# A change to a kernel

A Trainium2 kernel in raw Bass. Each change is traced through the code before it is run; then its result is given, and at the end why.

## The inputs

From the reference program:

~~~python
D_MODEL = 1024
BATCH = 1
SEQ = 256
DEPTH = 1
CHUNK = 64
PLE_DIM = 256
EPS = 1e-6
D_SGU = 1024
SGU_BLOCK = 128
SGU_HEADS = 8
SGU_HEAD_DIM = D_SGU // SGU_HEADS
D_CONV = 1024
CONV_WIDTH = 31
D_POOL = 1024
POOL_WINDOWS = (2, 4, 8, 16)
POOL_GROUPS = len(POOL_WINDOWS)
POOL_GROUP_DIM = D_POOL // POOL_GROUPS
N_BRANCH = 3
D_IN = 2 * D_SGU + 2 * D_CONV + D_POOL + N_BRANCH * D_MODEL
SPLITS = (2 * D_SGU, 2 * D_SGU + 2 * D_CONV, 2 * D_SGU + 2 * D_CONV + D_POOL)
D_FF = -(-8 * D_MODEL // (3 * 256)) * 256
HEAD_DIM = 64
N_HEADS_DIL = 8
N_HEADS_SB = 8
D_DIL = N_HEADS_DIL * HEAD_DIM
D_SB = N_HEADS_SB * HEAD_DIM
D_MIX = D_DIL + D_SB
DILATION_PATTERNS = ((128, 1), (512, 4), (2048, 16))
SB_BLOCK = 128
N_GROUPS = 4
EXPERTS_PER_GROUP = 8
N_EXPERTS = N_GROUPS * EXPERTS_PER_GROUP
TOP_K = 2
D_FF_EXPERT = D_MODEL // 2
MOE_BLOCK = 128
NORM_EPS = 1e-6
_drawn_inputs = setup_inputs
def setup_inputs(seed=0):
    out = dict(first_inputs(seed))
    for name, value in second_inputs(seed + 1).items():
        if name != "x":
            out[name + "_2"] = value
    return out
def setup_inputs(seed=0):
    import zlib
    import numpy as np
    out = dict(_drawn_inputs(seed))
    spreads = {}
    factors = {'g_sgu_v': 3.193,
     'b_sgu_v': 8.0,
     'b_dw': 3.369,
     'b_conv_ln': 6.66,
     'b_ada_2': 3.798,
     'g_mix_2': 8.0,
     'g_dil_out_2': 8.0,
     'g_sb_out_2': 8.0,
     'g_ffn_2': 8.0,
     'g_final_2': 2.873}
    for name, (base, spread) in spreads.items():
        noise = np.random.default_rng([zlib.crc32(name.encode()), seed]).standard_normal(out[name].shape)
        drawn = base * np.exp(spread * noise) if base else spread * noise
        out[name] = __import__('jax').numpy.asarray(drawn.astype(out[name].dtype))
    for name, factor in factors.items():
        out[name] = (out[name] * factor).astype(out[name].dtype)
    return out
~~~

## The kernel

This version passes the check below. Parts that the changes do not touch are left out, as marked.

~~~python
from contextlib import ExitStack
import numpy as np
import concourse.bass as bass
from concourse import mybir
F32 = mybir.dt.float32
F32R = mybir.dt.float32r
I32 = mybir.dt.int32
ALU = mybir.AluOpType
ACTF = mybir.ActivationFunctionType
AX = mybir.AxisListType.X
T = 256
D = 1024
NFF = 22
NE = 32
EPS = 1e-6
# ... lines 16 to 20 left out
def constants():
# ... lines 22 to 30 left out
    put("eps", np.full((128, 1), EPS))
# ... lines 32 to 37 left out
    put("mean", np.full((128, 128), 1.0 / D))
# ... lines 39 to 51 left out
    def wait_ge(self, sem, value):
        if value > self.seen.get(id(sem), 0):
            self.eng.wait_ge(sem, value)
            self.seen[id(sem)] = value
    def up(self, sem):
        n = self.count[id(sem)] = self.count.get(id(sem), 0) + 1
        self.latest = sem, n
        return sem
# ... lines 60 to 75 left out
def stream_plan():
    units, first = [], {}
    def plan(stage, name, half, r=slice(None), c=slice(None)):
        first.setdefault(stage, len(units))
        units.append(Unit(lambda I: I[name][0].reshape(-1, I[name].shape[-1])[r, c], half))
    def whole(stage, name, a):
        plan(stage, name, by_columns, c=slice(a, a + 256))
    def rows_of(stage, name, a, n):
        for j in range(n):
            for i in range(2):
                plan(stage, name, by_rows, slice(512 * i, 512 * i + 512), slice(a + 512 * j, a + 512 * j + 512))
# ... lines 87 to 102 left out
    def ada_unit():
        j, half = ADA_ORDER[len(ada) // 2], len(ada) % 2
        ada.append(len(units))
        plan("ada", "w_ada_2", None, slice(512 * half, 512 * half + 512), slice(512 * j, 512 * j + 512))
# ... lines 107 to 120 left out
    for c in range(11):
# ... lines 122 to 124 left out
        plan("wide", "w_ffn_out", by_rows, r=slice(256 * c, 256 * c + 256))
# ... lines 126 to 147 left out
           ("w_dw", 248), ("b_ada_2", 40))
N_COL = sum(n for _, n in COLUMNS)
EXPERT_WEIGHTS = []
for _x in range(NE + 1):
    if _x < NE:
# ... lines 153 to 158 stand in the diff
            return ctx.enter_context(nc.semaphore(name))
        ps = [ctx.enter_context(nc.psum_tensor(f"ps{i}", [128, 512], F32)) for i in range(8)]
        base = (nc.sbuf_base + 31) // 32 * 32
        def at(name, off, n, dt=F32, parts=128):
            assert base + 4 * (off + n) <= nc.sbuf_usable_end, (name, off, n)
            return nc.alloc_sbuf_tensor_at(name, [parts, n], dt, offset=base + 4 * off)[:, :]
        O_X, O_RAW, O_SPL, O_XA, O_XB, O_AR = 3456, 5504, 13696, 25984, 30080, 34176
        TOP = 53208
# ... lines 167 to 173 left out
        before, upto = c_("before"), c_("upto")
# ... lines 175 to 205 left out
        ADA = ar(0, 6144)
# ... lines 207 to 220 left out
        GATE = ADA[:, 5120:6144]
# ... lines 222 to 240 left out
        RING = ([at(f"ring{n}", TOP - 4096 - 4096 * n, 4096) for n in range(2)] +
                [at("ring2", O_RAW, 4096), at("ring3", O_XB, 4096), at("ring4", O_RAW + 4096, 4096)])
        for n in (1, 2, 3):
            RING.append(at(f"ring{n + 4}", O_SPL + 4096 * (w_out_units[n].n % NSP), 4096))
        RING.append(at("ring8", O_XA, 4096))
        SLOT = [r[:, 2048 * i:2048 * i + 2048] for r in RING for i in range(2)]
# ... lines 247 to 259 left out
        SE = [ar(512 + 256 * n, 256) for n in range(2)]
        SWT = [ar(6144 + 256 * n, 256) for n in range(2)]
        HS = [ar(6656 + 256 * n, 256) for n in range(2)]
        HE = [ar(10240 + 128 * n, 128) for n in range(2)]
        YP = [ar(8192 + 1024 * n, 1024) for n in range(2)]
# ... lines 265 to 271 stand in the diff
            NR += n
        def col(name, k):
            a = row_at[name][0] + k
            return COL[:, a:a + 1]
        def tap(k, c):
# ... lines 277 to 299 left out
        so4, so, soe = small(4), small(2), small(2)
# ... lines 301 to 303 left out
        d_ws, d_gmp, d_ada, d_gfp, d_p, d_wr, d_gfi, d_out = (sem(n) for n in (
            "d_ws", "d_gmp", "d_ada", "d_gfp", "d_p", "d_wr", "d_gfi", "d_out"))
# ... lines 306 to 313 left out
        (n_mm, tile0_mm, wsum_mm, mix_mm, mean_mm, pool_mm, wide_mm, xt_mm, mc_mm, mr_mm, sb_mm,
         sbs_mm, sv_mm, di_mm, dt_mm, dv_mm, os_mm, xo_mm, cb_mm, ss_mm, rt_mm, hn_mm, rk_mm, ov_mm, xg_mm, gu_mm,
         turn_mm, down_mm, y0_mm, y_mm) = (
            sem(n) for n in (
            "n_mm tile0_mm wsum_mm mix_mm mean_mm pool_mm wide_mm xt_mm mc_mm mr_mm sb_mm sbs_mm sv_mm "
            "di_mm dt_mm dv_mm os_mm xo_mm cb_mm ss_mm rt_mm hn_mm rk_mm ov_mm xg_mm gu_mm turn_mm down_mm y0_mm y_mm "
            ).split())
        (warm_ok, nsq_ok, dg_ok, v_ok, sig_ok, vs_ok, u_ok, z_ok, g_ok, sq_ok, crs_ok, silu_ok, vnorm_ok, ple_ok, post_ok,
         cond_ok, ffa_ok, pg_ok, hfa_ok, qkv_ok, mr_ok, sbe_ok, die_ok, osq_ok, hs_ok,
         rs_ok, hn_ok, ex_ok, xga_ok, hsa_ok, fin_ok) = (
            sem(n) for n in (
            "warm_ok nsq_ok dg_ok v_ok sig_ok vs_ok u_ok z_ok g_ok sq_ok crs_ok silu_ok vnorm_ok ple_ok post_ok cond_ok "
            "ffa_ok pg_ok hfa_ok qkv_ok mr_ok sbe_ok die_ok osq_ok hs_ok rs_ok hn_ok ex_ok xga_ok "
            "hsa_ok fin_ok "
            ).split())
        (blank_ok, rv_ok, vst_ok, vn_ok, glu_ok, tap_ok, cs_ok, wst_ok, tab_ok, mix_ok, pools_ok, cc_ok, cn_ok,
         bra_ok, brc_ok, brb_ok, az_ok, ada_ok, ffm_ok, mc_ok, pg2_ok, hf_ok, sbm_ok, sbw_ok, dim_ok, lt_ok,
         od_ok, ors_ok, xo_ok, cw_ok, sqa_ok, rsv_ok, route_ok, rk_ok, wl_ok, se_ok, sw_ok, xgv_ok, hsm_ok, he_ok,
         swt_ok, ypv_ok, so_ok) = (
# ... lines 333 to 335 left out
            "cw_ok sqa_ok rsv_ok route_ok rk_ok wl_ok se_ok sw_ok xgv_ok hsm_ok he_ok swt_ok ypv_ok so_ok "
            ).split())
        zero_ok = sem("zero_ok")
        bank_of, taken = {}, {}
# ... lines 340 to 354 left out
        for s, entry in enumerate(EXPERT_WEIGHTS):
            per_slot[place(s)] += 16
            slot_landed[entry] = per_slot[place(s)]
        def slot_of(entry):
            return place(EXPERT_WEIGHTS.index(entry))
        def tensor(e):
# ... lines 361 to 363 left out
            def bank(name):
                i = turn_at[0]
                while i in held:
                    i = (i + 1) % 8
                turn_at[0] = (i + 1) % 8
                bank_of[name] = i
                return i
            def claim(b):
                for s, n in free[b]:
                    w.wait_ge(s, n)
            def norm_tile(bb, n, tt, dg):
                w.wait_ge(dg_ok, 2 * n + tt + 1)
                for k in range(8):
                    o = (k % 2) * 256 + tt * 128
                    claim(bb[k // 2])
# ... lines 379 to 388 left out
            def fm_unit(v, name, xT, ready):
                u = units[v]
                H, L = k8(SPH[u.n % NSP]), k8(SPLO[u.n % NSP])
                b = bank(name)
                claim(b)
                for h in range(2):
                    c = slice(h * 128, h * 128 + 128)
# ... lines 396 to 403 left out
            def tm_part(stage, n, outs, xT, ready, tiles, done):
                u, i = units[first[stage] + n], n % 2
                H, L = k4(SPH[u.n % NSP]), k4(SPLO[u.n % NSP])
                for h in range(2):
                    w.wait_ge(lo_ok, 2 * u.n + h + 1)
                    for tt in tiles:
                        c = slice(tt * 128, tt * 128 + 128)
# ... lines 411 to 419 left out
            def tm_block(stage, j, xT, ready, part=(0, 1)):
                if 0 in part:
                    bb = [bank((stage, j, tt)) for tt in range(2)]
                    for b in bb:
                        claim(b)
# ... lines 425 to 428 left out
            def token_major(stage, xT, ready):
                bb = [bank((stage, j)) for j in range(4)]
                for b in bb:
                    claim(b)
# ... lines 433 to 438 left out
            def wide(v, bb, xT, start, stop, tiles=(0, 1)):
                u = units[v]
                H, L = k2(SPH[u.n % NSP]), k2(SPLO[u.n % NSP])
                for k in range(2):
                    w.wait_ge(lo_ok, 2 * u.n + k + 1)
                    for j in range(2 * tiles[0], 2 * tiles[-1] + 2):
                        cc, cn = slice((j // 2) * 128, (j // 2) * 128 + 128), slice((j % 2) * 512, (j % 2) * 512 + 512)
                        claim(bb[j])
# ... lines 447 to 452 left out
            def channel_mean(name, src):
                b = bank(name)
                claim(b)
                e.matmul(ps[b][:, 0:256], mean, src, start=True, stop=True).then_inc(w.up(mean_mm), 1)
                return b
            cb = bank("conv")
            held.add(cb)
            bb = [bank(("norm1", n)) for n in range(4)]
# ... lines 461 to 473 left out
            def wst_sums():
                w.wait_ge(wst_ok, 1)
                for i in range(2):
                    b = bank(("wsum", i))
                    claim(b)
# ... lines 479 to 481 left out
            def mix(i):
                b = bank(("mix", i))
                claim(b)
# ... lines 485 to 684 left out
            def sb_sums(g):
                w.wait_ge(sbm_ok, 5 * g + 5)
                for h in range(4):
                    b = bank(("sbs", g, h))
                    claim(b)
# ... lines 690 to 704 left out
            def values(name, P, V_, g):
                b = bank((name, g))
                claim(b)
# ... lines 708 to 713 left out
            def di_scores(g):
                w.wait_ge(qkv_ok, qkv_at[f"qd{g}"])
                w.wait_ge(qkv_ok, qkv_at[f"kd{g}"])
                for h in range(4 * g, 4 * g + 4):
                    b = bank(("di", h))
                    claim(b)
# ... lines 720 to 723 left out
            def di_turn(g):
                for h in range(4):
                    w.wait_ge(die_ok, 8 * g + 2 * h + 2)
                    b = bank(("dt", g, h))
                    claim(b)
# ... lines 729 to 732 left out
            def di_values(g):
                w.wait_ge(lt_ok, 4 * g + 4)
                b = bank(("den", g))
                claim(b)
# ... lines 737 to 740 left out
            def o_sum(kind, n):
                b = bank(("os", kind))
                claim(b)
# ... lines 744 to 748 left out
            def spread_gate(j):
                b = bank(("mr", j))
                claim(b)
                e.matmul(ps[b][:, :], ones, GATE[:, 512 * j:512 * j + 512], start=True, stop=True)\
                    .then_inc(w.up(mr_mm), 1)
                free[b] = [(mr_ok, j + 1)]
            def out_part(n, ks, start, stop):
                u = units[first["w_out_2"] + n]
                H, L = k8(SPH[u.n % NSP]), k8(SPLO[u.n % NSP])
                for h in range(2):
                    if start:
                        b = bank(("w_out_2", 2 * n + h))
                        claim(b)
                        held.add(b)
                    b = bank_of["w_out_2", 2 * n + h]
                    c = slice(h * 128, h * 128 + 128)
# ... lines 765 to 797 left out
            b = bank("cb")
            claim(b)
# ... lines 800 to 814 left out
            rb = [bank(("rt", tt)) for tt in range(2)]
            for b in rb:
                claim(b)
# ... lines 818 to 836 left out
            b = bank("ss")
            claim(b)
            w.wait_ge(sqa_ok, 6)
            for tt in range(2):
                c = slice(tt * 128, tt * 128 + 128)
# ... lines 842 to 847 left out
            for i in range(4):
                tt, half = i % 2, i // 2
                hb = bank(("hn", i))
                claim(hb)
# ... lines 852 to 860 left out
            yb = [bank(("y", j)) for j in range(4)]
            held.clear()
            held.update(yb)
            def turn_back(tt, half):
                claim(yb[2 * tt + half])
# ... lines 866 to 871 left out
            b = bank("rk")
            claim(b)
# ... lines 874 to 879 left out
            def gather(g):
                n = g % 2
                w.wait_ge(se_ok, 2 * g + 2)
                for i, k0 in enumerate((0, 4)):
                    b = bank(("xg", g, i))
                    claim(b)
# ... lines 886 to 893 left out
            def gate_up(x, quarters):
                g = x // 4
                if 0 in quarters:
                    b = bank(("gu", x))
                    claim(b)
                    held.add(b)
                b = bank_of["gu", x]
                for k in range(2 * quarters[0], 2 * quarters[-1] + 2):
                    w.wait_ge(xgv_ok if k < 4 else xga_ok, 4 * g + k % 4 + 1)
                    i = slot_of(("gu", x, k // 2))
                    w.wait_ge(slot_sem[i], slot_landed[("gu", x, k // 2)])
                    W = SLOT[i].rearrange("p (w k n) -> p w k n", w=2, k=2)
                    for q in range(4):
                        mm = e.matmul(ps[b][32 * q:32 * q + 32, 0:256], XG[g % 2][:, k, (x % 4) * 32:(x % 4) * 32 + 32],
                                      W[:, q // 2, k % 2, (q % 2) * 256:(q % 2) * 256 + 256], start=(k == 0),
                                      stop=(k == 7))
                    if k % 2:
                        mm.then_inc(w.up(gu_mm), 1)
# ... lines 912 to 978 stand in the diff
        def scalar(e):
            w = Seq(e)
            begun = [0]
            def warm(func):
                w.wait_ge(blank_ok, 1)
                w.wait_ge(warm_ok, w.n(warm_ok))
                e.activation(warmed, blank, func).then_inc(w.up(warm_ok), 1)
            def split_one():
# ... lines 987 to 989 left out
                for h in range(2):
                    if u.n >= NSP:
                        w.wait_ge(half_used, 2 * (u.n - NSP) + (h + 1 if u.same else 2))
                    e.activation(u.half(SPH[u.n % NSP], h), u.half(RAW[u.slot], h), ACTF.Copy).then_inc(w.up(hi_ok), 1)
# ... lines 994 to 996 left out
            def own():
                w.wait_ge(*w.latest)
            def root(ss, scale):
                own()
                return e.activation(ss, ss, ACTF.Sqrt, bias=c_("eps"), scale=scale)
            def diagonal(n, tt, ss, dg, inverted=None):
                w.wait_ge(rv_ok, inverted or 2 * n + tt + 1)
                e.activation(dg[:, 128 * tt:128 * tt + 128], ident, ACTF.Copy, scale=ss[:, tt:tt + 1])\
                    .then_inc(w.up(dg_ok), 1)
            def high(bank_name, dst, k0, scale):
                b = bank_of[bank_name]
                for k in range(k0, k0 + 2):
                    v = ps[b][:, (k - k0) * 256:(k - k0) * 256 + 256]
                    if scale:
                        e.activation(dst[0][:, k, :], v, ACTF.Copy, scale=scale(k)).then_inc(w.up(act_hi), 1)
                    else:
                        e.activation(dst[0][:, k, :], v, ACTF.Copy).then_inc(w.up(act_hi), 1)
# ... lines 1014 to 1016 left out
            for tt, d_x in enumerate((d_x0, d_x1)):
# ... lines 1018 to 1023 left out
                root(ss1[:, tt:tt + 1], 1.0 / D).then_inc(w.up(nsq_ok), 1)
# ... lines 1025 to 1056 left out
            def mix_high(i):
                w.wait_ge(mix_ok, 3 * i + 3)
                e.activation(XB[0][:, 2 * i:2 * i + 2, :], k2(ps[bank_of["mix", i]]), ACTF.Copy)\
                    .then_inc(w.up(act_hi), 1)
            for n in range(4):
# ... lines 1062 to 1066 left out
                if n == 0:
                    w.wait_ge(vn_ok, 2)
                    for tt in range(2):
                        e.activation(V[:, tt, :], V[:, tt, :], ACTF.Identity, bias=nb[:, tt:tt + 1],
                                     scale=mv[:, 2 * tt + 1:2 * tt + 2]).then_inc(w.up(vnorm_ok), 1)
# ... lines 1072 to 1074 left out
            for n in range(4):
# ... lines 1076 to 1078 left out
                e.activation(ZP[:, 2 * n:2 * n + 2, 16:272], k2(ps[bank_of["z", n]]), ACTF.Copy)\
# ... lines 1080 to 1095 left out
            def silu(c0):
                w.wait_ge(cn_ok, 2)
                for c in (c0, c0 + 1):
                    e.activation(CVO[:, c, :], CVO[:, c, :], ACTF.Silu, bias=col("b_conv_ln", c),
                                 scale=col("g_conv_ln", c)).then_inc(w.up(silu_ok), 1)
# ... lines 1101 to 1115 left out
            for n in range(4):
                e.activation(XB[0][:, 2 * n:2 * n + 2, :], CVO[:, 2 * n:2 * n + 2, :], ACTF.Copy)\
# ... lines 1118 to 1121 left out
            for n in range(4):
                w.wait_ge(half_used, 2 * units[first["pool_out"] + 3].n + 2)
                w.wait_ge(brb_ok, 2 * n + 2)
                e.activation(XA[0][:, 2 * n:2 * n + 2, :], k2(ps[bank_of["brb", n]]), ACTF.Copy)\
# ... lines 1126 to 1131 left out
            e.activation(PT[0], PR, ACTF.Copy).then_inc(w.up(act_hi), 1)
# ... lines 1133 to 1138 left out
            def post_root(p, tt, X0):
                w.wait_ge(x_ok, X0 + 4 * tt + 1)
                own()
                e.activation(ssp[p][:, tt:tt + 1], ss4[p][:, 2 * tt + 1:2 * tt + 2], ACTF.Sqrt, bias=sse[p][:, tt:tt + 1],
                             scale=1.0 / D).then_inc(w.up(post_ok), 1)
# ... lines 1144 to 1148 left out
            def norm_root(n, ss, tt, dg):
                root(ss[:, tt:tt + 1], 1.0 / D).then_inc(w.up(nsq_ok), 1)
# ... lines 1151 to 1172 left out
            for j in range(4):
                w.wait_ge(*ends[j])
                e.activation(PLE[:, j // 2, (j % 2) * 512:(j % 2) * 512 + 512], ps[bank_of["ple", j]][:, :], ACTF.Copy)\
                    .then_inc(w.up(ple_ok), 1)
            w.wait_ge(act_lo, part_at["norm2"] + 8)
            def ff_high(n):
                w.wait_ge(ffm_ok, lead(n))
                e.activation(FF[0][:, 2 * n:2 * n + 2, :], k2(ps[bank_of["fu", n]]), ACTF.Copy).then_inc(w.up(ffa_ok), 1)
# ... lines 1181 to 1199 left out
            def x2_high(tt):
                for half in range(2):
                    w.wait_ge(xt_mm, 2 * tt + half + 1)
                    e.activation(XB[0][:, 4 * half:4 * half + 4, 128 * tt:128 * tt + 128], k4(ps[bank_of["x2", tt, half]]),
                                 ACTF.Copy).then_inc(w.up(act_hi), 1)
# ... lines 1205 to 1219 left out
            def half_root(tt):
                w.wait_ge(rv_ok, 5)
                own()
                e.activation(ss3[:, tt:tt + 1], ss6[:, 2 * tt + 1:2 * tt + 2], ACTF.Sqrt, bias=sse3[:, tt:tt + 1],
                             scale=1.0 / D).then_inc(w.up(nsq_ok), 1)
# ... lines 1225 to 1248 left out
            for n in range(4):
                if n % 2 == 0:
                    w.wait_ge(n_mm, 13 + n)
                    for i in range(2):
                        k = 2 * n + 2 + i
                        e.activation(HF[:, k, :], ps[bank_of["norm3", n + 1]][:, 256 * i:256 * i + 256], ACTF.Identity,
                                     bias=MC[:, k:k + 1], scale=MC[:, 8 + k:9 + k]).then_inc(w.up(hfa_ok), 1)
# ... lines 1256 to 1258 left out
                e.activation(XB[0][:, 2 * n:2 * n + 2, :], HF[:, 2 * n:2 * n + 2, :], ACTF.Copy)\
                    .then_inc(w.up(act_hi), 1)
            def qk(kind):
# ... lines 1262 to 1264 left out
                e.activation(QK[kind[:2]][:, 2 * n:2 * n + 2, :], k2(ps[bank_of[kind]]), ACTF.Copy)\
                    .then_inc(w.up(qkv_ok), 1)
            def vv(kind):
                for tt in range(2):
                    w.wait_ge(*tm_end(kind, 0, tt))
                    e.activation(VV[kind][:, tt, :], ps[bank_of[kind, 0, tt]][:, :], ACTF.Copy)\
                        .then_inc(w.up(qkv_ok), 1)
            def sb_soft(g):
# ... lines 1273 to 1275 left out
                e.activation(LB[g], LB[g], ACTF.Exp, scale=-1.0).then_inc(w.up(sbe_ok), 1)
# ... lines 1277 to 1281 left out
            def di_soft(g):
                LC, hg = LB[g], 4 * g
                w.wait_ge(dim_ok, 7 * g + 7)
                for h in range(4):
                    for tt, o, n in ((0, 0, 128), (1, 128, 256)):
                        e.activation(LC[:, h, o:o + n], LC[:, h, o:o + n], ACTF.Exp,
                                     bias=mx3[:, tt, hg + h:hg + h + 1], scale=0.125).then_inc(w.up(die_ok), 1)
# ... lines 1289 to 1292 left out
            def spread_gate(j):
                w.wait_ge(mr_mm, j + 1)
                e.activation(GATE[:, 512 * j:512 * j + 512], ps[bank_of["mr", j]][:, :], ACTF.Copy)\
                    .then_inc(w.up(mr_ok), 1)
            def o_root(kind, n):
                w.wait_ge(os_mm, n + 1)
                v = ps[bank_of["os", kind]]
                e.activation(v[:, 256:512], v[:, 0:256], ACTF.Sqrt, bias=c_("eps"), scale=1.0 / 512)\
                    .then_inc(w.up(osq_ok), 1)
            def o_high(kind, n, g):
                w.wait_ge(ors_ok, 5 * n + 2 * g + 3)
                e.activation(XAO[kind][0][:, 2 * g:2 * g + 2, :], k2(ps[bank_of[kind + "v", g]]), ACTF.Copy)\
# ... lines 1305 to 1348 left out
            e.activation(rsx, ps[bank_of["ss"]][:, 0:2], ACTF.Sqrt, bias=c_("eps"), scale=1.0 / D)                .then_inc(w.up(rs_ok), 1)
            for i in range(4):
# ... lines 1351 to 1353 left out
                e.activation(HN[:, tt, 512 * half:512 * half + 512], ps[bank_of["hn", i]][:, :], ACTF.Copy,
                             scale=rsx[:, tt:tt + 1]).then_inc(w.up(hn_ok), 1)
# ... lines 1356 to 1359 left out
            def gather(g):
# ... lines 1361 to 1363 left out
                for k in range(4, 8):
                    e.activation(XG[g % 2][:, k, :], k4(ps[bank_of["xg", g, 1]])[:, k - 4, :], ACTF.Identity,
                                 bias=MC[:, 24 + k:25 + k], scale=MC[:, 32 + k:33 + k]).then_inc(w.up(xga_ok), 1)
            gather(0)
            spread_gate(1)
            for x in range(NE + 2):
                if x < NE:
                    w.wait_ge(gu_mm, 4 * x + 4)
                    if x >= 2:
                        w.wait_ge(turn_mm, x - 1)
                    e.activation(HS[x % 2][0:64, :], ps[bank_of["gu", x]][0:64, 0:256], ACTF.Silu)\
                        .then_inc(w.up(hsa_ok), 1)
                if x % 4 == 1 and x + 3 < NE:
# ... lines 1377 to 1379 left out
                    e.dma_start(GFI, I["g_final_2"].partition_broadcast(128)).then_inc(d_gfi, 16)
            warm(ACTF.Sqrt)
            def last_square(tt, nn):
                w.wait_ge(y_mm, NE + 2 * nn + tt)
                own()
                e.activation(JUNK, ps[bank_of["y", 2 * tt + nn]][:, :], ACTF.Square,
                             accum_out=so4[:, 2 * tt + nn:2 * tt + nn + 1]).then_inc(w.up(fin_ok), 1)
            def last_root(tt):
                w.wait_ge(so_ok, 2 * tt + 1)
                own()
                e.activation(so[:, tt:tt + 1], so4[:, 2 * tt + 1:2 * tt + 2], ACTF.Sqrt, bias=soe[:, tt:tt + 1],
                             scale=1.0 / D).then_inc(w.up(fin_ok), 1)
            for tt, nn in ((0, 0), (1, 0), (0, 1)):
                last_square(tt, nn)
# ... lines 1394 to 1403 stand in the diff
            def own():
                if w.latest:
                    w.wait_ge(*w.latest)
            def invert(ss, done):
                own()
# ... lines 1409 to 1412 left out
            def low(part, bank_name, dst, k0, scale, base=0):
                b = bank_of[bank_name]
                w.wait_ge(act_hi, part_at[part] + k0 - base + 2)
                for k in range(k0, k0 + 2):
                    v = ps[b][:, (k - k0) * 256:(k - k0) * 256 + 256]
                    own()
                    if scale:
                        e.scalar_tensor_tensor(out=dst[1][:, k, :], in0=v, scalar=scale(k), in1=dst[0][:, k, :],
# ... lines 1421 to 1423 left out
            def low_of(part, i, src, dst):
                k = slice(2 * i, 2 * i + 2)
# ... lines 1426 to 1429 left out
            def low_bank(part, i, b, dst):
                k = slice(2 * i, 2 * i + 2)
# ... lines 1432 to 1472 left out
            for tt in range(2):
                for nn in range(2):
                    own()
                    e.bn_stats(st[:, (tt * 2 + nn) * 6:(tt * 2 + nn) * 6 + 6],
                               V[:, tt, nn * 512:nn * 512 + 512]).then_inc(w.up(vst_ok), 1)
# ... lines 1478 to 1536 left out
            for g, (S_, width) in enumerate(zip((ZB, ZC, ZB, ZC), WIN)):
                k = slice(2 * g, 2 * g + 2)
# ... lines 1539 to 1609 left out
            e.memset(GATE, 0.0).then_inc(w.up(az_ok), 1)
            own()
            e.tensor_reduce(FOLD, ident.rearrange("p (q r) -> p r q", q=4), AX, ALU.add).then_inc(w.up(az_ok), 1)
            def post_gain(p, stage, grow, j, X0):
                tt, c, f = j // 2, slice((j % 2) * 512, (j % 2) * 512 + 512), ps[bank_of[stage, j]][:, :]
                w.wait_ge(post_ok, 6 * p + j + 1 + tt)
                own()
                if j % 2 == 0:
                    e.tensor_scalar(sse[p][:, tt:tt + 1], ss4[p][:, j:j + 1], 1.0 / D, EPS, ALU.mult, ALU.add)\
# ... lines 1619 to 1621 left out
            def post_add(p, stage, tt, X0):
# ... lines 1623 to 1625 left out
                for nn in range(2):
                    c, f = slice(nn * 512, nn * 512 + 512), ps[bank_of[stage, 2 * tt + nn]][:, :]
# ... lines 1628 to 1705 left out
            e.tensor_scalar(sse3, ss6.rearrange("p (t h) -> p t h", t=2)[:, :, 0], 1.0 / D, EPS, ALU.mult, ALU.add)\
# ... lines 1707 to 1871 left out
            def weights():
# ... lines 1873 to 1893 left out
            def gather(g):
# ... lines 1895 to 1903 left out
                if g == 0:
                    weights()
                if g >= 2:
                    w.wait_ge(turn_mm, 4 * (g - 1))
# ... lines 1908 to 1910 left out
                    e.tensor_scalar(XG[n][:, k, :], k4(ps[bank_of["xg", g, 0]])[:, k, :], MC[:, 32 + k:33 + k],
                                    MC[:, 24 + k:25 + k], ALU.mult, ALU.add).then_inc(w.up(xgv_ok), 1)
                for tt in range(2):
                    own()
                    e.tensor_tensor(SW[n][:, tt * 128:tt * 128 + 128].rearrange("p (x s) -> p x s", x=4),
# ... lines 1916 to 1923 stand in the diff
                    own()
                    e.tensor_reduce(over, WL[:, :, :].rearrange("p t n -> p (t n)"), AX, ALU.max)\
                        .then_inc(w.up(wl_ok), 1)
                    w.wait_ge(ov_mm, 1)
                    own()
                    e.tensor_scalar(left, ps[bank_of["ov"]][:, 0:1], 1.0, None, ALU.min).then_inc(w.up(wl_ok), 1)
                    own()
# ... lines 1931 to 1979 stand in the diff
            last_scale(0)
            last_gain(1, 1, 5)
            w.wait_ge(fin_ok, 6)
            invert(so[:, 1:2], so_ok)
            last_scale(1)
        def gpsimd(e):
            w = Seq(e)
            begun = [0]
            def split_one():
                u = split_order[begun[0]]
                begun[0] += 1
                for h in range(2):
                    w.wait_ge(hi_ok, 2 * u.n + h + 1)
# ... lines 1993 to 1998 left out
        def sync(e):
            w = Seq(e)
            def load(a, b):
                for v in range(a, b):
                    u = units[v]
                    if v == first["qs1"]:
                        w.wait_ge(half_used, 2 * units[wide_at[10]].n + 2)
                        for i in range(2):
                            e.dma_start(SLOT[i], I["gu"][0, i]).then_inc(slot_sem[i], 16)
# ... lines 2008 to 2025 left out
            for s, (kind, x, j) in enumerate(EXPERT_WEIGHTS):
# ... lines 2027 to 2047 left out
                    w.wait_ge(y0_mm, 1)
                elif old:
                    kind0, x0, j0 = EXPERT_WEIGHTS[old[-1]]
                    if kind0 == "gu":
                        w.wait_ge(gu_mm, 4 * x0 + j0 + 1)
# ... lines 2053 to 2063 stand in the diff
            block.vector(vector)
            block.gpsimd(gpsimd)
            block.sync(sync)
        general(nc, I, out, nc.values_load(FLAG[0:1, 0:1], min_val=0, max_val=1), d_out, HN, (MC[:, 32:40], MC[:, 24:32]),
                [bank_of["y", j] for j in range(4)], GATE, GFI, c_("eps"), ident, WL, RING, ps, (YP[1], k4(YP[0])))
        with nc.Block() as block:
            @block.sync
            def _(e):
                e.wait_ge(d_out, 64)
def general(nc, I, out, flag, d_out, HN, modulation, yb, gate, GFI, eps, ident, WL, ring, ps, room):
    TMP, HH = room
    HT, XS = k8(ring[4][:, 0:2048]), ring[4][:, 2048:4096].rearrange("p (t n) -> p t n", t=2)
    OUT, Y = (ring[i][:, 0:2048].rearrange("p (t n) -> p t n", t=2) for i in (5, 6))
    so, JUNK = ring[7][:, 0:2], ring[7][:, 1024:2048]
    half = [r[:, 2048 * i:2048 * i + 2048] for r in ring[0:3] for i in range(2)]
    S = [h.rearrange("p (w k n) -> p w k n", w=2, k=2) for h in half[0:4]]
    W = [h.rearrange("p (k n) -> p k n", k=4) for h in half[4:6]]
    gain, shift = modulation
    with ExitStack() as ctx:
# ... lines 2083 to 2085 left out
        with nc.If(flag > 0):
            nc.vector.memset(Y, 0.0)
            nc.all_engine_barrier()
            with nc.Block() as block:
                @block.sync
                def _(eng):
                    eng.wait_ge(d_out, 64)
# ... lines 2093 to 2109 left out
            with nc.Fori(0, NE) as x:
                with nc.Block() as block:
                    @block.sync
                    def _(eng):
                        for j, s in enumerate((s_0, s_0, s_1, s_1)):
                            eng.dma_start(half[j], I["gu"][bass.ds(x, 1), j].rearrange("a p n -> p (a n)")).then_inc(s, 16)
                        for j in range(2):
                            eng.dma_start(half[4 + j], I["dn"][bass.ds(x, 1), j].rearrange("a p n -> p (a n)"))\
# ... lines 2118 to 2155 left out
            with nc.Block() as block:
                @block.vector
                def _(eng):
# ... lines 2159 to 2163 left out
                    for tt in range(2):
                        eng.wait_ge(s_n, 2 * tt + 2)
                        eng.reciprocal(so[:, tt:tt + 1], so[:, tt:tt + 1]).then_inc(s_v, 1)
                        eng.wait_ge(s_v, 2 * tt + 5)
                        eng.scalar_tensor_tensor(out=OUT[:, tt, :], in0=XS[:, tt, :], scalar=so[:, tt:tt + 1], in1=GFI,
                                                 op0=ALU.mult, op1=ALU.mult).then_inc(s_v, 1)
                @block.scalar
                def _(eng):
                    for tt in range(2):
# ... lines 2173 to 2175 left out
                        eng.activation(JUNK, XS[:, tt, :], ACTF.Square, accum_out=so[:, tt:tt + 1]).then_inc(s_n, 1)
                        eng.wait_ge(s_n, 2 * tt + 1)
                        eng.activation(so[:, tt:tt + 1], so[:, tt:tt + 1], ACTF.Sqrt, bias=eps, scale=1.0 / D)\
                            .then_inc(s_n, 1)
                @block.sync
                def _(eng):
                    for tt in range(2):
                        eng.wait_ge(s_v, 2 * tt + 6)
                        eng.dma_start(out[0, 128 * tt:128 * tt + 128, :], OUT[:, tt, :]).then_inc(d_out, 16)
                    eng.wait_ge(d_out, 96)
def by_128(a):
    return a.reshape(-1, 128, a.shape[1]).transpose(1, 0, 2).reshape(128, -1)
def laid_out(inputs):
    I = {name: np.asarray(a) for name, a in inputs.items()}
# ... lines 2190 to 2192 left out
    gu = np.stack([I[n][0].reshape(NE, 4, 2, 128, 512) for n in ("w_gate_2", "w_up_2")], 2)
    out["gu"] = np.ascontiguousarray(gu.transpose(0, 1, 4, 2, 3, 5)).reshape(NE, 4, 128, 2048)
    out["dn"] = np.ascontiguousarray(I["w_down_2"][0].reshape(NE, 4, 128, 2, 512).transpose(0, 3, 2, 1, 4))\
        .reshape(NE, 2, 128, 2048)
# ... lines 2197 to 2201 left out
def kernel(**inputs):
# ... lines 2203 to 2205 left out
    arrays, I = {}, {}
    for name, a in laid_out(inputs).items():
        arrays[f"in_{name}"] = a = np.ascontiguousarray(a)
        I[name] = nc.dram_tensor(f"in_{name}", a.shape, mybir.dt.from_np(a.dtype), kind="ExternalInput").ap()
    cst, at = constants()
    arrays["in_cst"] = cst
    I["cst"] = nc.dram_tensor("in_cst", cst.shape, F32, kind="ExternalInput").ap()
    out = nc.dram_tensor("out_0", (1, T, D), F32, kind="ExternalOutput").ap()
# ... lines 2214 to 2216 left out
~~~

## The check

Each version is built for the chip and then run in the instruction-level simulator with its race detector on. The run must end, and the outputs must be finite and agree with the reference within bounds. A version can fail by a data race, a semaphore race, a deadlock, NaN or inf, wrong values, a read of memory that it has not written, or a refusal by the build. The simulator fills memory that was never written with NaN and refuses most reads of bytes that still belong to an earlier tile.

## Change 1, to the kernel above

~~~diff
--- before.py
+++ after.py
@@ -153,6 +153,7 @@
         EXPERT_WEIGHTS += [("gu", _x, q) for q in range(4)]
     if _x:
         EXPERT_WEIGHTS += [("dn", _x - 1, nn) for nn in range(2)]
+EXPERT_WEIGHTS[-8:] = EXPERT_WEIGHTS[-4:-2] + EXPERT_WEIGHTS[-8:-4] + EXPERT_WEIGHTS[-2:]
 def program(nc, I, out, const_at):
     with ExitStack() as ctx:
         def sem(name):
@@ -265,7 +266,7 @@
         o_xg = (const_at["dist"][0] + 7) // 8 * 8
         XG = [k8(at("xg0", o_xg, 1024)), k8(ar(7168, 1024))]
         GFI = at("gfi", o_xg, 1024)
-        JUNK, OUT = RING[4][:, 0:512], RING[5][:, 0:2048].rearrange("p (t n) -> p t n", t=2)
+        JUNK, OUT = RING[6][:, 0:512], RING[5][:, 0:2048].rearrange("p (t n) -> p t n", t=2)
         row_at, NR = {}, 0
         for name, n in COLUMNS:
             row_at[name] = NR, n
@@ -912,67 +913,86 @@
                 if 3 in quarters:
                     held.discard(b)
                     free[b] = [(hsm_ok, x + 1)]
-            def turn(x):
-                n, b = (x // 4) % 2, bank(("turn", x))
-                claim(b)
+            def turn_hidden(x, b):
                 w.wait_ge(hsm_ok, x + 1)
                 for j in range(2):
                     mm = e.transpose(ps[b][:, 64 * j:64 * j + 64], HS[x % 2][0:64, 128 * j:128 * j + 128],
                                      ident[0:64, 0:64])
+                return mm
+            def turn_weights(x, b):
+                n = (x // 4) % 2
                 w.wait_ge(sw_ok, 2 * (x // 4) + 2)
                 for tt in range(2):
                     o = tt * 128 + (x % 4) * 32
                     for q in range(4):
                         mm = e.matmul(ps[b][32 * q:32 * q + 32, 128 + 128 * tt:256 + 128 * tt], SW[n][:, o:o + 32], ident,
                                       start=True, stop=True)
-                mm.then_inc(w.up(turn_mm), 1)
+                return mm
+            def turn(x):
+                b = bank(("turn", x))
+                claim(b)
+                turn_hidden(x, b)
+                turn_weights(x, b).then_inc(w.up(turn_mm), 1)
                 free[b] = [(swt_ok, x + 1)]
-            def down(x):
-                bb = [bank(("dn", x, nn)) for nn in range(2)]
+            def down(x, nns=(0, 1)):
                 w.wait_ge(he_ok, x + 1)
-                for nn in range(2):
+                for nn in nns:
+                    b = bank(("dn", x, nn))
                     i = slot_of(("dn", x, nn))
                     W = k4(SLOT[i])
-                    claim(bb[nn])
+                    claim(b)
                     w.wait_ge(slot_sem[i], slot_landed[("dn", x, nn)])
                     for j in range(4):
-                        mm = e.matmul(ps[bb[nn]][32 * j:32 * j + 32, :], HE[x % 2][:, 32 * j:32 * j + 32],
+                        mm = e.matmul(ps[b][32 * j:32 * j + 32, :], HE[x % 2][:, 32 * j:32 * j + 32],
                                       W[:, 2 * (j % 2) + j // 2, :], start=True, stop=True)
                     mm.then_inc(w.up(down_mm), 1)
-                    free[bb[nn]] = [(ypv_ok, 2 * x + nn + 1)]
-            def scatter(x):
+                    free[b] = [(ypv_ok, 2 * x + nn + 1)]
+            def scatter(x, nns=(0, 1), tts=(0, 1)):
                 w.wait_ge(swt_ok, x + 1)
-                for nn in range(2):
+                for nn in nns:
                     w.wait_ge(ypv_ok, 2 * x + nn + 1)
-                    for tt in range(2):
+                    for tt in tts:
                         mm = e.matmul(ps[yb[tt * 2 + nn]][:, :], SWT[x % 2][:, tt * 128:tt * 128 + 128],
                                       YP[x % 2][:, nn * 512:nn * 512 + 512], start=False, stop=(x == NE - 1))
                         if x == NE - 1 or (nn and tt):
                             mm.then_inc(w.up(y_mm), 1)
             gather(0)
-            for x in range(NE + 2):
+            for x in range(NE - 1):
                 if x == 3:
                     b = bank("ov")
                     claim(b)
                     w.wait_ge(wl_ok, 2)
                     e.matmul(ps[b][:, 0:1], ones, over, start=True, stop=True).then_inc(w.up(ov_mm), 1)
                     free[b] = [(wl_ok, 3)]
-                if x < NE:
-                    gate_up(x, (0, 1))
+                gate_up(x, (0, 1))
                 if x == 0:
                     spread_gate(1)
-                if x == NE:
-                    turn(x - 1)
                 if x >= 2:
                     scatter(x - 2)
-                if x < NE:
-                    gate_up(x, (2, 3))
-                if 1 <= x < NE:
+                gate_up(x, (2, 3))
+                if x:
                     turn(x - 1)
-                if 1 <= x <= NE:
                     down(x - 1)
                 if x % 4 == 1 and x + 3 < NE:
                     gather(x // 4 + 1)
+            scatter(NE - 3)
+            turn(NE - 2)
+            down(NE - 2)
+            gate_up(NE - 1, (0,))
+            b = bank(("weights", NE - 1))
+            claim(b)
+            turn_weights(NE - 1, b).then_inc(w.up(turn_mm), 1)
+            free[b] = [(swt_ok, NE)]
+            scatter(NE - 2)
+            gate_up(NE - 1, (1, 2, 3))
+            b = bank(("turn", NE - 1))
+            claim(b)
+            turn_hidden(NE - 1, b).then_inc(w.up(turn_mm), 1)
+            down(NE - 1, (0,))
+            scatter(NE - 1, (0,), (0,))
+            down(NE - 1, (1,))
+            scatter(NE - 1, (0,), (1,))
+            scatter(NE - 1, (1,))
         split_order = [u for u in units if u.half]
         def next_split(v):
             return min(len(split_order), sum(u.half is not None for u in units[:v + 1]) + NSP - 1)
@@ -1394,10 +1414,12 @@
             last_root(0)
             last_square(1, 1)
             last_root(1)
-            for tt in range(2):
-                w.wait_ge(so_ok, 9 if tt else 6)
+            for tt, scaled in ((0, 6), (1, 9)):
+                w.wait_ge(so_ok, scaled)
                 e.activation(OUT[:, tt, 512:1024], OUT[:, tt, 512:1024], ACTF.Copy, scale=so[:, tt:tt + 1])\
                     .then_inc(w.up(fin_ok), 1)
+            own()
+            e.dma_start(out[0, 128:256, 512:1024], OUT[:, 1, 512:1024]).then_inc(d_out, 16)
         def vector(e):
             w = Seq(e)
             tapped = [0, 0, 0]
@@ -1916,8 +1938,36 @@
                                     SE[n][:, tt * 128:tt * 128 + 128].rearrange("p (x s) -> p x s", x=4),
                                     WC[:, tt, 4 * g:4 * g + 4].unsqueeze(2).broadcast_to((128, 4, 32)), ALU.mult)\
                         .then_inc(w.up(sw_ok), 1)
+            def inner(x):
+                h = HS[x % 2]
+                w.wait_ge(hsa_ok, x + 1)
+                own()
+                e.tensor_tensor(h[0:64, :], h[0:64, :], ps[bank_of["gu", x]][64:128, 0:256], ALU.mult)\
+                    .then_inc(w.up(hsm_ok), 1)
+            def hidden(y):
+                w.wait_ge(turn_mm, y + 1 if y < NE - 1 else NE + 1)
+                if y >= 2:
+                    w.wait_ge(down_mm, 2 * y - 2)
+                own()
+                e.tensor_copy(HE[y % 2], ps[bank_of["turn", y]][:, 0:128]).then_inc(w.up(he_ok), 1)
+            def scatter_weights(y, b, turned):
+                w.wait_ge(turn_mm, turned)
+                if y >= 2:
+                    w.wait_ge(y_mm, y - 1)
+                own()
+                e.tensor_copy(SWT[y % 2], ps[b][:, 128:384]).then_inc(w.up(swt_ok), 1)
+            def outputs(y):
+                w.wait_ge(mr_ok, 2)
+                for nn in range(2):
+                    c = slice(nn * 512, nn * 512 + 512)
+                    w.wait_ge(down_mm, 2 * y + nn + 1)
+                    if y >= 2:
+                        w.wait_ge(y_mm, y - 1)
+                    own()
+                    e.tensor_tensor(YP[y % 2][:, c], ps[bank_of["dn", y, nn]][:, :], GATE[:, c], ALU.mult)\
+                        .then_inc(w.up(ypv_ok), 1)
             gather(0)
-            for x in range(NE + 2):
+            for x in range(NE):
                 if x == 3:
                     own()
                     e.tensor_scalar(WL[:, :, :], RK[:, :, :], float(CAP), None, ALU.is_gt).then_inc(w.up(wl_ok), 1)
@@ -1931,49 +1981,37 @@
                     e.tensor_copy(FLAG[:, :], left).then_inc(w.up(wl_ok), 1)
                     own()
                     e.tensor_tensor(WL[:, :, :], WL[:, :, :], WC[:, :, :], ALU.mult).then_inc(w.up(wl_ok), 1)
-                if x < NE:
-                    h = HS[x % 2]
-                    w.wait_ge(hsa_ok, x + 1)
-                    own()
-                    e.tensor_tensor(h[0:64, :], h[0:64, :], ps[bank_of["gu", x]][64:128, 0:256], ALU.mult)\
-                        .then_inc(w.up(hsm_ok), 1)
-                if 1 <= x <= NE:
-                    y = x - 1
-                    w.wait_ge(turn_mm, y + 1)
-                    if y >= 2:
-                        w.wait_ge(down_mm, 2 * y - 2)
-                    own()
-                    e.tensor_copy(HE[y % 2], ps[bank_of["turn", y]][:, 0:128]).then_inc(w.up(he_ok), 1)
-                    if y >= 2:
-                        w.wait_ge(y_mm, y - 1)
-                    own()
-                    e.tensor_copy(SWT[y % 2], ps[bank_of["turn", y]][:, 128:384]).then_inc(w.up(swt_ok), 1)
-                    w.wait_ge(mr_ok, 2)
-                    for nn in range(2):
-                        c = slice(nn * 512, nn * 512 + 512)
-                        w.wait_ge(down_mm, 2 * y + nn + 1)
-                        own()
-                        e.tensor_tensor(YP[y % 2][:, c], ps[bank_of["dn", y, nn]][:, :], GATE[:, c], ALU.mult)\
-                            .then_inc(w.up(ypv_ok), 1)
+                if x < NE - 1:
+                    inner(x)
+                if x >= 1:
+                    hidden(x - 1)
+                    scatter_weights(x - 1, bank_of["turn", x - 1], x)
+                    outputs(x - 1)
                 if x % 4 == 1 and x + 3 < NE:
                     gather(x // 4 + 1)
+            scatter_weights(NE - 1, bank_of["weights", NE - 1], NE)
+            inner(NE - 1)
+            hidden(NE - 1)
+            outputs(NE - 1)
             w.wait_ge(d_gfi, 16)
-            def last_gain(tt, nn, squares):
+            def last_gain(tt, nn, squared):
                 c = slice(nn * 512, nn * 512 + 512)
-                w.wait_ge(fin_ok, squares)
-                if nn == 0:
-                    own()
-                    e.tensor_scalar(soe[:, tt:tt + 1], so4[:, 2 * tt:2 * tt + 1], 1.0 / D, EPS, ALU.mult, ALU.add)\
-                        .then_inc(w.up(so_ok), 1)
+                w.wait_ge(fin_ok, squared)
                 own()
                 e.tensor_tensor(OUT[:, tt, c], ps[bank_of["y", 2 * tt + nn]][:, :], GFI[:, c], ALU.mult)\
                     .then_inc(w.up(so_ok), 1)
+            def last_mean(tt):
+                w.wait_ge(fin_ok, tt + 1)
+                own()
+                e.tensor_scalar(soe[:, tt:tt + 1], so4[:, 2 * tt:2 * tt + 1], 1.0 / D, EPS, ALU.mult, ALU.add)\
+                    .then_inc(w.up(so_ok), 1)
             def last_scale(tt):
                 own()
                 e.tensor_scalar(OUT[:, tt, 0:512], OUT[:, tt, 0:512], so[:, tt:tt + 1], None, ALU.mult)\
                     .then_inc(w.up(so_ok), 1)
-            last_gain(0, 0, 1)
-            last_gain(1, 0, 2)
+            for tt in range(2):
+                last_mean(tt)
+                last_gain(tt, 0, tt + 1)
             last_gain(0, 1, 3)
             w.wait_ge(fin_ok, 4)
             invert(so[:, 0:1], so_ok)
@@ -2053,11 +2091,10 @@
                     else:
                         w.wait_ge(down_mm, 2 * x0 + j0 + 1)
                 e.dma_start(SLOT[i], I[kind][x, j]).then_inc(slot_sem[i], 16)
-            for tt in range(2):
-                for nn in range(2):
-                    c = slice(nn * 512, nn * 512 + 512)
-                    w.wait_ge(*((fin_ok, 7 + tt) if nn else (so_ok, 7 + 3 * tt)))
-                    e.dma_start(out[0, 128 * tt:128 * tt + 128, c], OUT[:, tt, c]).then_inc(d_out, 16)
+            for tt, nn, scaled in ((0, 0, (so_ok, 7)), (0, 1, (fin_ok, 7)), (1, 0, (so_ok, 10))):
+                c = slice(nn * 512, nn * 512 + 512)
+                w.wait_ge(*scaled)
+                e.dma_start(out[0, 128 * tt:128 * tt + 128, c], OUT[:, tt, c]).then_inc(d_out, 16)
         with nc.Block() as block:
             block.tensor(tensor)
             block.scalar(scalar)
~~~

### Trace

1. Hunks in order.
- H1: reorders the last 8 entries of `EXPERT_WEIGHTS`; touches `place`, `slot_landed`, `slot_sem`.
- H2: `JUNK` moves from `RING[4]` to `RING[6]`.
- H3 (tensor): `turn` split; `down` and `scatter` take subsets; loop runs 0..30, then a written tail; new bank `("weights", 31)`; `turn_mm` gains one increment.
- H4 (scalar): a new store of `OUT[:, 1, 512:1024]` on `d_out`.
- H5, H6 (vector): expert body split into functions, tail reordered, `last_mean` split out.
- H7 (sync): three stores instead of four.

2. H1. The old tail is dn29 (2), gu31 (4), dn30 (2), dn31 (2). The last 8 become dn30, gu31, dn31. The new tensor tail consumes `down(30)`, `gate_up(31)`, `down(31)`, the same order. A reload waits on the slot's previous tenant (`gu_mm`, `4 * x0 + j0 + 1`, or `down_mm`, `2 * x0 + j0 + 1`), looked up from the same list. `down_mm` still counts 61, 62 for expert 30 and 63, 64 for expert 31, so these waits name the right matmuls. `place` is left out.

3. H2. `RING[6]` holds `SLOT[13]` in its first 2048 columns, so `JUNK` overlaps `SLOT[13]`. `OUT` is `SLOT[11]`, unmoved. The first `JUNK` write is `last_square(0, 0)` after `y_mm >= 32`. In the old order that followed both halves of `down(31)`. In the new order `y_mm` reaches 32 at `scatter(31, (0,), (0,))`, before `down(31, (1,))`. Can `JUNK` or `OUT` overlap the slot of dn(31,1), entry 191, still to be read? `last_gain(0, 0)` writes `OUT` after `outputs(31)`, which waits `down_mm >= 64`; that closes `OUT`. For `JUNK` it depends on `place(191)`, which is left out. Entries up to dn(31,0) were consumed by matmuls before the one that raises 32. The Trainium skill, TensorE page, states that matmuls complete in program order. Only entry 191 in slot 13 would conflict, and the printed lines cannot decide it.

4. `turn_mm` values. `turn(0..30)` give 1..31, `turn_weights(31)` gives 32, `turn_hidden(31)` gives 33. Vector: `hidden(y)` waits y+1, and 33 for y = 31; `scatter_weights(31, …, NE)` waits 32. Scalar Silu for x = 31 waits `turn_mm >= 30`, `turn(29)`, the last tensor reader of `HS[1]`. All agree.

5. `y_mm` values. `scatter(0..30)` give 1..31. Expert 31 gives (nn0,tt0) 32, (nn0,tt1) 33, (nn1,tt0) 34, (nn1,tt1) 35. `last_square` waits `NE + 2 * nn + tt`: 32, 33, 34, 35. Each square reads a different `yb` bank from the one then written.

6. Cycle test of the tail. The tensor loop ends at x = 30: `gate_up(30)`, `scatter(28)`, `turn(29)`, `down(29)`. The vector trip x = 30 runs `inner(30)`, `hidden(29)`, `scatter_weights(29)`, `outputs(29)`, giving `swt_ok` 30 and `ypv_ok` 60.
- `scatter(29)` needs those: met; `y_mm` 30.
- `turn(30)` needs `hsm_ok` 31: met.
- Vector x = 31: `hidden(30)` needs `turn_mm` 31 and `down_mm` 58, giving `he_ok` 31 for `down(30)`. `scatter_weights(30)` needs `y_mm` 29. `outputs(30)` needs `down_mm` 61, 62.
- `scatter_weights(31)` needs `turn_mm` 32 and `y_mm` 30, both issued before `scatter(30)`, which needs `swt_ok` 31 and `ypv_ok` 62.
- `inner(31)` needs `hsa_ok` 32, hence `gu_mm` 128, from `gate_up(31, (1, 2, 3))`, which depends on no later vector work.
- `turn_hidden(31)` needs `hsm_ok` 32; `hidden(31)` gives `he_ok` 32; `down(31, (0,))`, `outputs` nn0 gives `ypv_ok` 63; `scatter` (0,0); `down(31, (1,))` gives 64; `ypv_ok` 64.
The data waits form no cycle; bank claims follow.

7. Bank rotation. `yb` holds four banks; call the other four A, B, C, D in turn order. `gather(7)` at x = 25 is the last two-bank extra. Each later trip takes four banks. Trip 30: gu30 = A, turn29 = B, dn29 = C, D. A is released from `held` after quarter 3.
- `turn(30)` = A; free is `(hsm_ok, 31)`: met.
- dn30 nn0 = B, free `(swt_ok, 30)`; nn1 = C, free `(ypv_ok, 59)`.
- gu31 = D, free `(ypv_ok, 60)`, held.
- weights31 = A, free `(swt_ok, 31)`, from `scatter_weights(30)`, which follows `hidden(30)` through `own()`, so both reads of A are done. It needs nothing later on tensor.
- `gate_up(31, (1, 2, 3))` releases D with `(hsm_ok, 32)`.
- turn31 = B, free `(ypv_ok, 61)`: met. No new `free[B]` is set.
- dn31 nn0 = C, free `(ypv_ok, 62)`; nn1 = D, free `(hsm_ok, 32)`, after `inner(31)` read D, itself after the Silu read of D.
B is not allocated again in the printed tail, so the missing `free` entry is never consulted. Allocating inside `down`'s loop gives the same bank sequence as before.

8. Does interleaving break the gu31 accumulation? D takes k = 0 with `start=True`, then `turn_weights` starts in A and `scatter(30)` adds into `yb`. The Trainium skill, PSUM page, says a first matmul clears bits only in its own bank and quadrants. D keeps its bits for k = 2..7.

9. PSUM collisions. The same page warns that two engines on one bank and quadrant collide even at different columns. `scatter_weights(31)` reads A while tensor writes `yb` and D. `hidden(31)` reads B after `turn_mm` 33, while `down(31)` waits for `he_ok` 32. `outputs` nn0 reads C while tensor writes D. `last_gain(tt, nn)` waits `fin_ok` 1, 2, 3, 5, after each square of the same bank. All are separate banks or ordered.

10. SBUF double buffers. `SWT[1]` for expert 31 is written after `y_mm` 30, `scatter(29)` finished. `HE[1]` waits `down_mm` 60. `YP[y % 2]` waits `y_mm` y-1 explicitly. `turn_weights(31)` reads `SW[1]` after `sw_ok` 16, from `gather(7)`; no gather follows. `HS[1]`: Silu, then `inner(31)` at `hsa_ok` 32, then the transpose at `hsm_ok` 32.

11. `so_ok` values: mean0 1, gain00 2, mean1 3, gain10 4, gain01 5, invert0 6, scale0 7, gain11 8, invert1 9, scale1 10. This equals the old sequence; `last_root` waits 1 and 3, the scalar scales wait 6 and 9. `last_mean(tt)` waits `fin_ok` tt+1, the accumulator of that square.

12. Stores. `fin_ok` 7 and 8 are the scalar scales. Sync stores (0,0) at `so_ok` 7, (0,1) at `fin_ok` 7, (1,0) at `so_ok` 10. The scalar store follows `own()`, which waits `fin_ok` 8, so its source is complete. The scalar queue already issues the `GFI` load with matching dtypes. Four stores of disjoint regions add 16 each; the only printed waits on `d_out` are for 64 and 96, full totals. `general` waits 64 before its own stores.

13. Weighing. Every semaphore count agrees with its constant, the bank rotation closes on claims that are met, and no cycle appears. The riskiest access is the `JUNK` write in `last_square(0, 0)`, now free to run beside `down(31, (1,))`. `w.wait_ge(y_mm, NE + 2 * nn + tt)` orders it after every weight slot except that of entry 191, whose place is left out. The printed lines show no fault, so the forecast is a pass, with a data race on `SLOT[13]` as the remaining risk.

Verdict before the run: it passes the check (chance of passing: 77 in 100).

### Result

The version passed the check. It also gave the right result on a Trainium2 chip.

## Why change 1 passed

A near version failed with a data race:

~~~text
PsumBankConflict: PSUM bank conflict (core 0): DVE READ(ps2) and the earlier Activation READ(ps2) both use PSUM bank 2, partitions 0-31, and nothing orders them: the earlier instruction is Activation instruction #501 and engine DVE is only synchronized with Activation instructions through #499.
Prior Instruction I-8375 : ACT Activation wait:S[warm_ok]>=7 out=[dt.float32@ring6_126_set:[[4096, 128], [1, 512]], dt.float32@SM_52_set+484:[[600, 128], [1, 1]]] in=[dt.float32@ps2_set:[[512, 128], [1, 512]], 0, 1, 0] func=ActivationFunctionType.Square  update:S[fin_ok]++1
[cut]
~~~

From that version to this one (the hunks that bear on the fault; 3 others are left out):

~~~diff
--- before.py
+++ after.py
@@ -1993,7 +1995,7 @@
             outputs(NE - 1)
             w.wait_ge(d_gfi, 16)
-            def last_gain(tt, nn):
+            def last_gain(tt, nn, squared):
                 c = slice(nn * 512, nn * 512 + 512)
-                w.wait_ge(y_mm, NE + 2 * nn + tt)
+                w.wait_ge(fin_ok, squared)
                 own()
                 e.tensor_tensor(OUT[:, tt, c], ps[bank_of["y", 2 * tt + nn]][:, :], GFI[:, c], ALU.mult)\
@@ -2004,21 +2006,19 @@
                 e.tensor_scalar(soe[:, tt:tt + 1], so4[:, 2 * tt:2 * tt + 1], 1.0 / D, EPS, ALU.mult, ALU.add)\
                     .then_inc(w.up(so_ok), 1)
-            def last_scale(tt, nn):
-                c = slice(nn * 512, nn * 512 + 512)
-                own()
-                e.tensor_scalar(OUT[:, tt, c], OUT[:, tt, c], so[:, tt:tt + 1], None, ALU.mult).then_inc(w.up(so_ok), 1)
-            last_gain(0, 0)
-            last_gain(1, 0)
+            def last_scale(tt):
+                own()
+                e.tensor_scalar(OUT[:, tt, 0:512], OUT[:, tt, 0:512], so[:, tt:tt + 1], None, ALU.mult)\
+                    .then_inc(w.up(so_ok), 1)
             for tt in range(2):
                 last_mean(tt)
-            last_gain(0, 1)
-            last_gain(1, 1)
+                last_gain(tt, 0, tt + 1)
+            last_gain(0, 1, 3)
             w.wait_ge(fin_ok, 4)
             invert(so[:, 0:1], so_ok)
-            last_scale(0, 0)
+            last_scale(0)
+            last_gain(1, 1, 5)
             w.wait_ge(fin_ok, 6)
             invert(so[:, 1:2], so_ok)
-            last_scale(1, 0)
-            last_scale(0, 1)
+            last_scale(1)
         def gpsimd(e):
             w = Seq(e)
~~~

Each `y` bank is read twice at the end: by ScalarE's `Square` in `last_square` and by VectorE's multiply in `last_gain`. The Trainium skill, PSUM page, states that two engines on one bank and quadrant collide, reads against reads included, and that colliding readers mostly get wrong data. The message applies the same rule.

The line that holds is `w.wait_ge(fin_ok, squared)`. `fin_ok` counts the squares (0,0), (1,0), (0,1) as 1, 2, 3, `last_root(0)` as 4 and square (1,1) as 5. The calls pass `tt + 1`, 3 and 5, so every gain follows the square of its own bank. The kernel before the change had this wait too.

The near version waited `w.wait_ge(y_mm, NE + 2 * nn + tt)` instead. That is the value on which the square starts, so both readers were ordered after TensorE but not against each other. I-8375 is a `Square` of `ps2` into `ring6`, which is `JUNK`. Its wait on `warm_ok` marks it as `last_square(0, 0)`, whose `own()` follows `warm(ACTF.Sqrt)`. The message does not name the VectorE read; it is likely `last_gain(0, 0)`, which there came before any `fin_ok` wait. The near version on a chip: not run.

The trace in hindsight. The forecast was right. Step 9 decided it: it matched the `last_gain` waits, `fin_ok` 1, 2, 3, 5, to the square of each bank. One clause of step 9 is false, though its conclusion holds: `outputs` nn0 does not read C while TensorE writes D, since `scatter(NE - 1, (0,), (0,))` waits for `ypv_ok` 63 before `down(NE - 1, (1,))` is issued. Step 13 ranked the `JUNK` write as riskiest, while the near version broke at the double read closed in step 9. Steps 2, 3 and 13 rested on `place`, left out; step 11 took one `so_ok` increment for `invert`, whose body is partly left out. The run with the race detector settles the open doubt for the checker: the `JUNK` write does not race with the weights read by `down(31, (1,))`.

To carry over. When reordering a tail in which ScalarE and VectorE both read one PSUM bank, check that one reader is ordered after the other's read, for example by a wait on the other's completion semaphore at the count of that bank's read. A shared wait on the matmul semaphore orders neither against the other.
